# A change to a kernel

A Trainium2 kernel in Tile for eight cores. Each change is traced through the code before it is run; then its result is given, and at the end why.

## The inputs

From the reference program:

~~~python
D_MODEL = 1024
BATCH = 1
SEQ = 1024
DEPTH = 2
N_A_LAYERS = DEPTH // 2
N_B_LAYERS = DEPTH - N_A_LAYERS
CHUNK = 128
A_WIDTH = 2 * D_MODEL
A_GROUPS = 8
A_GROUP_CH = A_WIDTH // A_GROUPS
HEAD_DIM = 64
N_Q_HEADS = D_MODEL // HEAD_DIM
N_KV_HEADS = 4
Q_PER_KV = N_Q_HEADS // N_KV_HEADS
B_WIDTH = N_Q_HEADS * HEAD_DIM
KV_WIDTH = N_KV_HEADS * HEAD_DIM
WINDOW = 128
BLOCK = 128
EPS = 1e-6
kernel_name = "yoco_gmlp_swa_sink_hybrid"
_drawn_inputs = setup_float32
def setup_float32(seed: int = 0) -> dict:
    key = jax.random.key(0)
    ks = jax.random.split(key, 20)
    f32 = jnp.float32
    nrm = lambda k, shape, scale: jax.random.normal(k, shape, f32) * scale
    x = jax.random.normal(ks[0], (BATCH, SEQ, D_MODEL), f32)
    a_w_in = nrm(ks[1], (N_A_LAYERS, D_MODEL, 3 * A_WIDTH), D_MODEL ** -0.5)
    a_ln_g = 1.0 + nrm(ks[2], (N_A_LAYERS, A_WIDTH), 0.05)
    a_ln_b = nrm(ks[3], (N_A_LAYERS, A_WIDTH), 0.02)
    a_w_s = nrm(ks[4], (N_A_LAYERS, A_GROUPS, CHUNK, CHUNK), CHUNK ** -0.5)
    a_b_s = 1.0 + nrm(ks[5], (N_A_LAYERS, A_GROUPS, CHUNK), 0.1)
    a_w_out = nrm(ks[6], (N_A_LAYERS, A_WIDTH, D_MODEL), A_WIDTH ** -0.5)
    a_pre_g = 1.0 + nrm(ks[7], (N_A_LAYERS, D_MODEL), 0.05)
    a_post_g = 1.0 + nrm(ks[8], (N_A_LAYERS, D_MODEL), 0.05)
    kv_norm_g = 1.0 + nrm(ks[9], (D_MODEL,), 0.05)
    w_k = nrm(ks[10], (D_MODEL, KV_WIDTH), D_MODEL ** -0.5)
    w_v = nrm(ks[11], (D_MODEL, KV_WIDTH), D_MODEL ** -0.5)
    b_w_in = nrm(ks[12], (N_B_LAYERS, D_MODEL, 2 * B_WIDTH), D_MODEL ** -0.5)
    b_sinks = nrm(ks[13], (N_B_LAYERS, N_Q_HEADS), 0.5)
    b_w_out = nrm(ks[14], (N_B_LAYERS, B_WIDTH, D_MODEL), B_WIDTH ** -0.5)
    b_pre_g = 1.0 + nrm(ks[15], (N_B_LAYERS, D_MODEL), 0.05)
    b_post_g = 1.0 + nrm(ks[16], (N_B_LAYERS, D_MODEL), 0.05)
    return {"x": x, "a_w_in": a_w_in, "a_ln_g": a_ln_g, "a_ln_b": a_ln_b, "a_w_s": a_w_s,
            "a_b_s": a_b_s, "a_w_out": a_w_out, "a_pre_g": a_pre_g, "a_post_g": a_post_g,
            "kv_norm_g": kv_norm_g, "w_k": w_k, "w_v": w_v, "b_w_in": b_w_in, "b_sinks": b_sinks,
            "b_w_out": b_w_out, "b_pre_g": b_pre_g, "b_post_g": b_post_g}
def setup_float32(seed=0):
    import zlib
    import numpy as np
    out = dict(_drawn_inputs(seed))
    spreads = {}
    factors = {'a_ln_b': 5.672}
    for name, (base, spread) in spreads.items():
        noise = np.random.default_rng([zlib.crc32(name.encode()), seed]).standard_normal(out[name].shape)
        drawn = base * np.exp(spread * noise) if base else spread * noise
        out[name] = __import__('jax').numpy.asarray(drawn.astype(out[name].dtype))
    for name, factor in factors.items():
        out[name] = (out[name] * factor).astype(out[name].dtype)
    return out
def setup_inputs():
    return {k: jnp.asarray(v).astype(jnp.bfloat16) for k, v in setup_float32(0).items()}
~~~

## The kernel

This version passes the check below. Parts that the changes do not touch are left out, as marked.

~~~python
from contextlib import ExitStack
import numpy as np
import ml_dtypes
import concourse.bass as bass
from concourse import mybir
from concourse.libnrt import (
    PhysicalAddress,
    get_dma_mask_from_physical,
    logical_to_physical_core_id,
)
AF = mybir.ActivationFunctionType
ALU = mybir.AluOpType
AX = mybir.AxisListType
BF = mybir.dt.bfloat16
F32 = mybir.dt.float32
I16 = mybir.dt.int16
PE = mybir.EngineType.PE
POOL = mybir.EngineType.Pool
DVE = mybir.EngineType.DVE
ACT = mybir.EngineType.Activation
P = 128
D = 1024
KT = 8
EPS = 1e-6
DEPTH = 4
NH = 16
SLOPES = [2.0 ** (-8.0 * (h + 1) / NH) for h in range(NH)]
BIG = 1.0e30
def input_shard_spec():
    return {}
def _consts():
    t = np.arange(P)[:, None]
    c = np.arange(P)[None, :]
    ident = (t == c).astype(np.float32)
    triu = (t <= c).astype(np.float32)
    prevm = (c > t).astype(np.float32)
    base = np.concatenate([ident, triu, prevm], axis=1)
    near = np.where(c <= t, t - c, P + t - c).astype(np.float32)
    first = np.where(c <= t, t - c, BIG).astype(np.float32)
    d = np.stack([first, near])
    c0, c1 = 2.0 ** 0.5, 2.0
    rows = np.zeros((P, 4), np.float32)
    rows[:, 0] = 1.0 / c0
    rows[:, 1] = 1.0 / c1
    rows[0:64, 2] = -0.125 * c0
    rows[64:128, 2] = -0.125 * c1
    return base.astype(ml_dtypes.bfloat16), d.astype(ml_dtypes.bfloat16), rows
def kernel(tc, ins, outs):
# ... lines 49 to 55 left out
    out_d = outs[0]
# ... lines 57 to 59 left out
    notzero = nc.sync.snap((pid + 7) // 8, min_val=0, max_val=1)
# ... lines 61 to 66 left out
    ):
        pb_cm = tc.psum_pool(name="pb", bufs=4)
        pb = pb_cm.__enter__()
        st_peer = sp.tile([P, 4], F32, name="st_peer")
        y_recv = sp.tile([P, D], BF, name="y_recv")
        kv_prev = sp.tile([P, 768], BF, name="kv_prev")
        gath = [sp.tile([P, D], BF, name=f"gath{i}") for i in range(1, 8)]
        with tc.collective(
            replica_groups=[list(range(8))],
            shared_outs=[st_peer[:], y_recv[:], kv_prev[:]] + [g[:] for g in gath],
            sems=11,
        ) as cc:
            def send(slot, make, recv=None, acquire=()):
                for arm in tc.SwitchCoreId([POOL], n=256):
                    lg = arm.logical
                    rank = lg % 8
                    for dst_rank, dst_ap, src_ap in make(rank):
                        ph = logical_to_physical_core_id(
                            lg - rank + dst_rank, arm.node_id_4, trn_type="TRN2"
                        )
                        pa_ = PhysicalAddress.from_phys(ph)
                        mask = get_dma_mask_from_physical(int(arm) % 128, ph)
                        cc.remote_dma(
                            dst_ap,
                            src_ap,
                            remote_sem=cc.sems[slot],
                            pid=pa_.pnc,
                            routing_id=pa_.rid,
                            dma_engine_mask=mask,
                        )
                    inc = recv(rank)
                    if inc:
                        cc.wait_inc(cc.sems[slot], inc, acquire=list(acquire))
            def final_gather(fin):
                for arm in tc.SwitchCoreId([POOL], n=256):
                    lg = arm.logical
                    rank = lg % 8
                    if rank:
                        ph = logical_to_physical_core_id(
                            lg - rank, arm.node_id_4, trn_type="TRN2"
                        )
                        pa_ = PhysicalAddress.from_phys(ph)
                        cc.remote_dma(
                            gath[rank - 1][:],
                            fin[:],
                            remote_sem=cc.sems[3 + rank],
                            pid=pa_.pnc,
                            routing_id=pa_.rid,
                            dma_engine_mask=get_dma_mask_from_physical(int(arm) % 128, ph),
                        )
                    else:
                        for q in range(1, 8):
                            cc.wait_inc(
                                cc.sems[3 + q], n_eng(0, q), acquire=[gath[q - 1][:]]
                            )
            def n_eng(a, b):
                return 16 if (a // 4) == (b // 4) else 8
            x_all = x_d[0]
            def rows_of(idx):
                return x_all[bass.ds(idx * P, P), :]
            x_own = sp.tile([P, D], BF, name="x_own")
            x_peer = sp.tile([P, D], BF, name="x_peer")
            base = sp.tile([P, 3 * P], BF, name="base")
            nc.scalar.dma_start(out=base[:], in_=base_d[:, :])
            gr = sp.tile([32, P], BF, name="gr")
# ... lines 132 to 135 left out
            def ld(out, in_):
                inst = nc.sync.dma_start(out=out, in_=in_)
                ins_ = inst.ins
                if len(big) >= DEPTH:
                    tc.add_manual_dep(
# ... lines 141 to 148 left out
            wv = wp.tile([P, KT, D], BF, tag="w0", name="wv")
            wu = wp.tile([P, KT, D], BF, tag="w1", name="wu")
            wz = wp.tile([P, KT, D], BF, tag="w2", name="wz")
            w_in_k = w_in_d[0].rearrange("(k p) n -> p k n", p=P)
            def ld_v(k):
                nc.sync.dma_start(
                    out=wv[:, k, :],
                    in_=w_in_k[:, k, bass.ds(half * D + 2 * D, D)],
                )
# ... lines 158 to 172 left out
            ws = sp.tile([P, 4, P], BF, name="ws")
            brow = sp.tile([2, D], BF, name="brow")
            trow = sp.tile([2, 512], BF, name="trow")
            nc.gpsimd.memset(brow[:], 1.0)
            rows = sp.tile([P, 4], F32, name="rows")
# ... lines 178 to 189 left out
            def ld_u(f):
                ld(
                    wu[:, :, bass.ts(f, 256)],
                    w_in_k[:, :, bass.ds(half * D + f * 256, 256)],
                )
            def ld_z(f):
                ld(
                    wz[:, :, bass.ts(f, 256)],
                    w_in_k[:, :, bass.ds(half * D + 4 * D + f * 256, 256)],
                )
# ... lines 200 to 202 left out
            wo = wp.tile([P, KT, D], BF, name="wo")
# ... lines 204 to 206 left out
            gpa = sp.tile([P, D], BF, name="gpa")
            gpb = sp.tile([P, D], BF, name="gpb")
            ld(gpa[:], ins["a_post_g"][0].partition_broadcast(P))
            ld(gpb[:], ins["b_post_g"][0].partition_broadcast(P))
            wkv = wp.tile([P, KT, 512], BF, name="wkv")
# ... lines 212 to 217 left out
            dist = sp.tile([P, P], BF, name="dist")
            sink = sp.tile([P, NH], BF, name="sink")
# ... lines 220 to 224 left out
            wq = wp.tile([P, KT, D], BF, tag="w0", name="wq")
            wzb = wp.tile([P, KT, D], BF, tag="w1", name="wzb")
# ... lines 227 to 235 left out
            wob = wp.tile([P, KT, D], BF, tag="w2", name="wob")
            wob_k = ins["b_w_out"][0].rearrange("(k p) n -> p k n", p=P)
            def ld_wob(after):
                for k in range(KT):
                    first = nc.sync.dma_start(out=wob[:, k, :], in_=wob_k[:, k, :])
                    if k == 0:
                        tc.add_manual_dep(
                            first.ins,
                            after.name,
                            mybir.DependencyInfo(
                                mybir.DependencyClass.Sync, mybir.DependencyReason.DATA
                            ),
                            reason="leave the queues to the exchange",
                        )
# ... lines 250 to 252 left out
            neghalf = sp.tile([P, 2], F32, name="neghalf")
            nc.gpsimd.memset(neghalf[:], -0.5)
            ones_f = sp.tile([P, P], F32, name="ones_f")
            nc.gpsimd.memset(ones_f[:], 1.0)
            ones_b = sp.tile([P, 1], BF, name="ones_b")
# ... lines 258 to 260 left out
            ident_f = sp.tile([P, P], F32, name="ident_f")
            tiny = sp.tile([P, 4], F32, name="tiny")
            warm = sp.tile([P, 512], BF, name="warm")
            nc.vector.memset(warm[:], 0.0)
            nc.vector.memset(tiny[:], 0.0)
            nc.scalar.activation(tiny[:, 0:1], tiny[:, 1:2], AF.Gelu_apprx_tanh)
            def keep_warm(ps, n, cols=512):
                for _ in range(n):
                    nc.tensor.matmul(
                        ps,
                        warm[:, 0:P],
                        warm[:, 0:cols],
                        start=True,
                        stop=True,
                        skip_group_check=True,
                    )
            wm = pb.tile([P, 512], F32, tag="b", name="wm")
            keep_warm(wm[:], 7)
            gains = sp.tile([P, 32], F32, name="gains")
            gps = pb.tile([P, 32], BF, tag="b", name="gps")
# ... lines 281 to 283 left out
            ssx = sp.tile([P, 2], F32, name="ssx")
            rstd_x = sp.tile([P, 2], F32, name="rstd_x")
            msx = sp.tile([P, 2], F32, name="msx")
            xTg = sp.tile([P, KT, 2, P], BF, tag="xs", name="xTg")
            v_sb = [sp.tile([P, D], BF, name=f"v_sb{i}") for i in range(2)]
            vps = [
                [pa.tile([P, 512], F32, tag="ac"[i], name=f"vps{i}{c}") for c in range(2)]
                for i in range(2)
            ]
            def x_prep(i, xt):
                sq = rp.tile([P, D], BF, tag="sq", name="sq")
                nc.scalar.activation(sq[:], xt[:], AF.Square, accum_out=ssx[:, i : i + 1])
                for q in range(2):
                    xps = pb.tile([P, 4, P], BF, tag="b", name="xps")
# ... lines 298 to 305 left out
            def v_mm(k, i, c):
                nc.tensor.matmul(
                    vps[i][c][:],
                    xTg[:, k, i, :],
                    wv[:, k, bass.ts(c, 512)],
                    start=(k == 0),
                    stop=(k == KT - 1),
                )
            def v_k(k, i):
                for c in range(2):
                    v_mm(k, i, c)
# ... lines 317 to 321 left out
            ssxe = sp.tile([P, 1], F32, name="ssxe")
            nc.vector.tensor_scalar_add(ssxe[:], ssx[:, 0:1], D * EPS)
# ... lines 324 to 330 left out
            rbc = pb.tile([P, 2, P], F32, tag="b", name="rbc")
            for i in range(2):
                dg = rp.tile([P, P], F32, tag="dg", name="dg")
                nc.vector.tensor_scalar_mul(dg[:], ident_f[:], rstd_x[:, i : i + 1])
                nc.tensor.matmul(rbc[:, i, :], ones_f[:], dg[:], start=True, stop=True)
            hT = sp.tile([P, KT, 2, P], BF, tag="hh", name="hT")
# ... lines 337 to 345 left out
            gps2 = pb.tile([P, 32], BF, tag="b", name="gps2")
            nc.tensor.transpose(gps2[:, 0:32], gr[0:32, :], ident[0:32, 0:32])
            nc.vector.tensor_copy(gains[:, 8:32], gps2[:, 8:32])
            ghalf = sp.tile([P, 8], F32, name="ghalf")
# ... lines 350 to 352 left out
            wcT = sp.tile([P, 4, P], BF, name="wcT")
            wps = pb.tile([P, 4, P], BF, tag="b", name="wps")
# ... lines 355 to 359 left out
            stats = sp.tile([P, 2, 2, 6], F32, name="stats")
            st_own = sp.tile([P, 4], F32, name="st_own")
            st_send = sp.tile([P, 4], F32, name="st_send")
# ... lines 363 to 377 left out
            send(
                0,
                lambda r: [(r ^ 1, st_peer[:], st_send[:])],
                lambda r: 16,
                [st_peer[:]],
# ... lines 383 to 387 left out
            def uz_mm(w, f2, name):
                ps = pb.tile([P, 2, 256], F32, tag="b", name=name)
# ... lines 390 to 400 left out
            def u_part(f2):
                ups = uz_mm(wu, f2, "ups")
                u_sb = rp.tile([P, 2, 256], BF, tag="u_sb", bufs=4, name="u_sb")
                nc.scalar.activation(u_sb[:], ups[:], AF.Gelu_apprx_tanh)
                uzs[f2] = [u_sb]
            def z_part(f2):
                zps = uz_mm(wz, f2, "zps")
                t_sb = rp.tile([P, 2, 256], BF, tag="t_sb", name="t_sb")
                nc.scalar.activation(t_sb[:], zps[:], AF.Tanh, scale=0.5)
                a_sb = rp.tile([P, 2, 256], BF, tag="a_sb", bufs=4, name="a_sb")
                nc.vector.scalar_tensor_tensor(
                    a_sb[:], t_sb[:], 1.0, zps[:], ALU.add, ALU.mult
                )
                uzs[f2].append(a_sb)
            rps = pb.tile([1, 512], F32, tag="b", name="rps")
# ... lines 416 to 420 left out
            corr = sp.tile([P, KT, P], F32, tag="cf", name="corr")
            for q in range(2):
                cps = pb.tile([P, 4, P], F32, tag="b", name="cps")
# ... lines 424 to 434 left out
            st_m = sp.tile([P, 2], F32, name="st_m")
            st_d = sp.tile([P, 2], F32, name="st_d")
            st_v = sp.tile([P, 2], F32, name="st_v")
            ln_r = sp.tile([P, 2], F32, name="ln_r")
            ln_b = sp.tile([P, 2], F32, name="ln_b")
# ... lines 440 to 462 left out
            s_sb = sp.tile([P, KT, 2, P], BF, tag="xs", name="s_sb")
            def spatial(q):
                sps = pa.tile([P, 2, 2, P], F32, tag="a", name="sps")
# ... lines 466 to 485 left out
            y_t = [sp.tile([P, KT, P], BF, name=f"y_t{i}") for i in range(2)]
            def us_part(f2):
                us = rp.tile([P, 2, 256], BF, tag="us", name="us")
                nc.vector.tensor_tensor(
                    us[:],
                    uzs[f2][0][:],
                    s_sb[:, 2 * f2 : 2 * f2 + 2, :, :].rearrange("p j i t -> p j (i t)"),
                    ALU.mult,
                )
                uzs[f2].append(us)
            def y_part(f2, i):
                u_sb, a_sb, us = uzs[f2]
                nc.vector.tensor_tensor(
                    y_t[i][:, 2 * f2 : 2 * f2 + 2, :],
                    us[:, :, bass.ts(i, P)],
                    a_sb[:, :, bass.ts(i, P)],
                    ALU.mult,
                )
            def yprod(f2):
                us_part(f2)
                y_part(f2, 1)
# ... lines 507 to 525 left out
            distw = sp.tile([P, KT, P], BF, name="distw")
# ... lines 527 to 529 left out
            gpa32 = sp.tile([P, D], BF, name="gpa32")
            nc.vector.tensor_scalar_mul(gpa32[:], gpa[:], 32.0)
            gpb32 = sp.tile([P, D], BF, name="gpb32")
            nc.vector.tensor_scalar_mul(gpb32[:], gpb[:], 32.0)
            nsink = sp.tile([P, NH], F32, name="nsink")
            nc.vector.tensor_scalar_mul(nsink[:], sink[:], -1.0)
            lg = sp.tile([P, NH, P + 2], F32, name="lg")
            nc.vector.tensor_copy(lg[:, :, P], nsink[:])
            ppy = [pa.tile([P, 512], F32, tag="c", name=f"ppy{c}") for c in range(2)]
            cols = [(0, 512), (512, 256), (768, 256)]
            ssy = sp.tile([P, 4], F32, name="ssy")
            yg = sp.tile([P, D], BF, name="yg")
            y_out = sp.tile([P, D], BF, name="y_out")
            hps = [pb.tile([P, 4, P], F32, tag="b", name=f"hps{q}") for q in range(2)]
            def y_mm(ps, i, c0, n, fs, last):
                for f in fs:
                    nc.tensor.matmul(
                        ps[:, 0:n],
                        y_t[i][:, f, :],
                        wo[:, f, bass.ds(c0, n)],
                        start=(f == 0),
                        stop=(f == last),
                    )
# ... lines 553 to 556 left out
            nc.scalar.copy(y_out[:, 0:512], ppy[0][:])
            nc.vector.tensor_copy(y_out[:, 512:1024], ppy[1][:])
            send(1, lambda r: [(r ^ 1, y_recv[:], y_out[:])], lambda r: 16, [y_recv[:]])
            yps = [
                pa.tile([P, 512], F32, tag="a", name="yps0"),
                pa.tile([P, 512], F32, tag="a", name="yps1"),
                pa.tile([P, 512], F32, tag="c", name="yps2"),
            ]
            yap = [yps[i][:, 0:n] for i, (c0, n) in enumerate(cols)]
            def ss_part(ps, acc):
                n = ps.shape[1]
                sqy = rp.tile([P, 512], BF, tag="sq", name="sqy")
                nc.scalar.activation(sqy[:, 0:n], ps, AF.Square, accum_out=acc)
            def rms_pow(a, name):
                r = sp.tile([P, 1], F32, name=name)
                nc.gpsimd.tensor_tensor(r[:], a, neghalf[:, 0:1], ALU.pow)
                return r
            def g_part(dst, ps, g, c0):
                n = ps.shape[1]
                nc.vector.tensor_tensor(
                    dst[:, bass.ds(c0, n)], ps, g[:, bass.ds(c0, n)], ALU.mult
                )
            sums = sp.tile([P, 2, 3], F32, name="sums")
            def yy_part(i):
                c0, n = cols[i]
                junk = rp.tile([P, 512], BF, tag="sq", name="junk")
                nc.scalar.activation(
                    junk[:, 0:n], yg[:, bass.ds(c0, n)], AF.Square, accum_out=sums[:, 0, i : i + 1]
                )
            def xy_mul(i):
                c0, n = cols[i]
                xyp = rp.tile([P, 512], BF, tag="sqx", bufs=3, name="xyp")
                nc.vector.tensor_tensor(
                    xyp[:, 0:n], x_own[:, bass.ds(c0, n)], yg[:, bass.ds(c0, n)], ALU.mult
                )
                return xyp
            def xy_sum(i, xyp):
                c0, n = cols[i]
                junk = rp.tile([P, 512], BF, tag="sq", name="junk")
                nc.scalar.activation(
                    junk[:, 0:n], xyp[:, 0:n], AF.Copy, scale=2.0, accum_out=sums[:, 1, i : i + 1]
                )
            def y_add(i):
                c0, n = cols[i]
                nc.tensor.matmul(
                    yap[i], ident, y_recv[:, bass.ds(c0, n)], start=False, stop=True
                )
# ... lines 604 to 628 left out
            sya = sp.tile([P, 1], F32, name="sya")
# ... lines 630 to 634 left out
            dgy = sp.tile([P, P], BF, name="dgy")
            nc.vector.tensor_scalar_mul(dgy[:], ident, ry[:, 0:1])
            xyp1 = xy_mul(1)
            xyp2 = xy_mul(2)
            yy_part(2)
            xy_sum(1, xyp1)
            xy_sum(2, xyp2)
            keep = pb.tile([P, 512], F32, tag="b", name="keep")
# ... lines 643 to 655 left out
            hkq = sp.tile([P, 2, KT, P], BF, tag="hh", name="hkq")
            hTk = hkq[:, 0]
            hTq = hkq[:, 1]
            def hk_part(q):
                nc.vector.tensor_tensor(
                    hTk[:, q * 4 : q * 4 + 4, :],
                    hps[q][:],
                    gains[:, 16 + q * 4 : 20 + q * 4].unsqueeze(2).to_broadcast([P, 4, P]),
                    ALU.mult,
                )
            def hq_part(q):
                for j in range(4):
                    k = q * 4 + j
                    nc.scalar.activation(
                        hTq[:, k, :], hps[q][:, j, :], AF.Copy, scale=gains[:, 24 + k : 25 + k]
                    )
            hk_part(0)
            hk_part(1)
            hq_part(0)
            hq_part(1)
            ssh = sp.tile([P, 4], F32, name="ssh")
            nc.vector.tensor_reduce(ssh[:, 0:2], sums[:], AX.X, ALU.add)
            nc.vector.scalar_tensor_tensor(
                ssh[:, 2:3], ssh[:, 0:1], ry[:, 0:1], ssh[:, 1:2], ALU.mult, ALU.add
            )
            nc.vector.scalar_tensor_tensor(
                ssh[:, 3:4], ssh[:, 2:3], ry[:, 0:1], ssxe[:], ALU.mult, ALU.add
            )
            rh = rms_pow(ssh[:, 3:4], "rh")
            rh32 = sp.tile([P, 1], F32, name="rh32")
            nc.vector.tensor_scalar_mul(rh32[:], rh[:], 32.0)
            rh16 = sp.tile([P, 1], F32, name="rh16")
            nc.vector.tensor_scalar_mul(rh16[:], rh[:], 16.0)
            kps2 = pa.tile([P, 256], F32, tag="a", name="kps2")
            vps2 = pa.tile([P, 256], F32, tag="a", name="vps2")
            for q in range(2):
                for c, ps in enumerate((kps2, vps2)):
                    for k in range(4 * q, 4 * q + 4):
                        nc.tensor.matmul(
                            ps[:],
                            hTk[:, k, :],
                            wkv[:, k, bass.ts(c, 256)],
                            start=(k == 0),
                            stop=(k == KT - 1),
                        )
            kv = sp.tile([P, 768], BF, name="kv")
            nc.vector.tensor_scalar_mul(
                kv[:, 0:512].rearrange("p (j u d) -> p j u d", j=4, u=2),
                kps2[:]
                .rearrange("p (j d) -> p j d", j=4)
                .unsqueeze(2)
                .to_broadcast([P, 4, 2, 64]),
                rh32[:, 0:1],
            )
            v_copy = nc.scalar.activation(
                kv[:, 512:768], vps2[:], AF.Copy, scale=rh32[:, 0:1]
            )
            ld_wob(v_copy.ins)
            send(
                3,
                lambda r: [((r + 1) % 8, kv_prev[:], kv[:])],
                lambda r: n_eng(r, (r + 7) % 8),
                [kv_prev[:]],
            )
            rhi = sp.tile([P, 1], F32, name="rhi")
            nc.vector.reciprocal(rhi[:], rh32[:])
            srh = sp.tile([P, 2], F32, name="srh")
            nc.vector.tensor_scalar_mul(srh[:], rows[:, 0:2], rh32[:, 0:1])
            dist_r = sp.tile([P, KT, P], F32, tag="xs", name="dist_r")
# ... lines 725 to 731 left out
            h1 = sp.tile([P, D], F32, tag="cf", name="h1")
            def h1_part(c):
                nc.vector.scalar_tensor_tensor(
                    h1[:, bass.ts(c, 512)],
                    yg[:, bass.ts(c, 512)],
                    ry[:, 0:1],
                    x_own[:, bass.ts(c, 512)],
                    ALU.mult,
                    ALU.add,
                )
            qT = sp.tile([P, KT, P], BF, name="qT")
            def q_mm(b, qps, js):
                for j in js:
                    p = b * 4 + j
                    for k in range(KT):
                        nc.tensor.matmul(
                            qps[:, j, :],
                            wq[:, k, bass.ts(p, P)],
                            hTq[:, k, :],
                            start=(k == 0),
                            stop=(k == KT - 1),
                        )
            def q_out(b, qps, j0, n):
                nc.scalar.activation(
                    qT[:, b * 4 + j0 : b * 4 + j0 + n, :],
                    qps[:, j0 : j0 + n, :],
                    AF.Copy,
                    scale=rows[:, 2:3],
                )
            kT = sp.tile([P, 4, 2, P], BF, name="kT")
            vd = sp.tile([P, 256], BF, name="vd")
            def kt_part(src, u):
                kps = pa.tile([P, 4, P], BF, tag="a", name="kps")
                for j in range(4):
                    nc.tensor.transpose(kps[:, j, :], src[:, bass.ts(j, P)], ident)
                nc.vector.tensor_copy(kT[:, :, u, :], kps[:])
            sz = sp.tile([P, NH, 64], BF, name="sz")
            def z_mm(c, zp, ks):
                for k in ks:
                    nc.tensor.matmul(
                        zp[:],
                        hTq[:, k, :],
                        wzb[:, k, bass.ts(c, 512)],
                        start=(k == 0),
                        stop=(k == KT - 1),
                    )
            tzs = {}
            def z_tanh(c, zp):
                tzs[c] = rp.tile([P, 512], BF, tag="tz", name="tz")
                nc.scalar.activation(tzs[c][:], zp[:], AF.Tanh, scale=rh16[:, 0:1])
            def z_out(c, zp, a=0, b=8):
                nc.vector.scalar_tensor_tensor(
                    sz[:, c * 8 + a : c * 8 + b, :].rearrange("p h d -> p (h d)"),
                    tzs[c][:, 64 * a : 64 * b],
                    1.0,
                    zp[:, 64 * a : 64 * b],
                    ALU.add,
                    ALU.mult,
                )
            negm = sp.tile([P, NH], F32, name="negm")
            den = sp.tile([P, NH], F32, name="den")
            rr = sp.tile([P, NH], F32, name="rr")
            pm_mask = prevm.bitcast(I16).unsqueeze(1).to_broadcast([P, 2, P])
            y2 = sp.tile([P, D], BF, name="y2")
            y2T = sp.tile([P, KT, P], BF, name="y2T")
            pexp = sp.tile([P, NH, P + 2], BF, name="pexp")
            szr = sp.tile([P, NH, 64], BF, name="szr")
# ... lines 799 to 801 left out
            def att_qk(j):
                att = [
                    pt.tile([P, 2, 2, P], F32, tag="t", name=f"att{par}") for par in range(2)
                ]
                for i in range(2):
                    for par in range(2):
                        ps = slice(par * 64, par * 64 + 64)
                        nc.tensor.matmul(
                            att[par][:, i, :, :].rearrange("p u t -> p (u t)"),
                            qT[ps, 2 * j + i, :],
                            kT[ps, j, :, :].rearrange("p u t -> p (u t)"),
                            start=True,
                            stop=True,
                            skip_group_check=True,
                        )
                return att
            def att_cp(att):
                for a in att:
                    nc.vector.copy_predicated(a[:, :, 0, :], pm_mask, a[:, :, 1, :])
            def att_min(j, att, n):
                i, par = n // 2, n % 2
                h = 4 * j + n
                nc.vector.tensor_tensor_reduce(
                    lg[:, h, 0:P],
                    att[par][:, i, 0, :],
                    dist_r[:, 2 * j + i, :],
                    srh[:, par : par + 1],
                    nsink[:, h : h + 1],
                    ALU.add,
                    ALU.min,
                    negm[:, h : h + 1],
                )
            def att_exp(h):
                nc.scalar.activation(
                    pexp[:, h, 0 : P + 1],
                    lg[:, h, 0 : P + 1],
                    AF.Exp,
                    bias=negm[:, h : h + 1],
                    scale=-1.0,
                    accum_out=den[:, h : h + 1],
                )
            def att_soft(j, att):
                for n in range(4):
                    att_min(j, att, n)
                for n in range(4):
                    att_exp(4 * j + n)
            def att_rr(h0, n=4):
                hb = slice(h0, h0 + n)
                nc.vector.reciprocal(rr[:, hb], den[:, hb])
            def att_sz(h0, n=4):
                hb = slice(h0, h0 + n)
                nc.gpsimd.tensor_tensor(
                    szr[:, hb, :],
                    sz[:, hb, :],
                    rr[:, hb].unsqueeze(2).to_broadcast([P, n, 64]),
                    ALU.mult,
                )
            def att_pt(h0, n=4, ptp=None):
                if ptp is None:
                    ptp = pa.tile([P, 4, P], BF, tag="c", name="ptp")
                for i in range(n):
                    nc.tensor.transpose(ptp[:, i, :], pexp[:, h0 + i, 0:P], ident)
                pTs[h0] = ptp
            def att_pte(h0, copy, n=4):
                pT = rp.tile([P, 4, P], BF, tag="pT", bufs=4, name="pT")
                copy(pT[:, 0:n, :], pTs[h0][:, 0:n, :])
                pTs[h0] = pT
            def att_mask(h0, eng, n=4):
                pTo = rp.tile([P, 4, P], BF, tag="pTo", bufs=4, name="pTo")
                eng.tensor_tensor(
                    pTo[:, 0:n, :],
                    pTs[h0][:, 0:n, :],
                    triu.unsqueeze(1).to_broadcast([P, n, P]),
                    ALU.mult,
                )
                pTs[h0] = (pTs[h0], pTo)
            def att_o(h0, n=4, ot=None):
                pT, pTo = pTs[h0]
                j = h0 // 4
                if ot is None:
                    ot = pa.tile([P, 512], F32, tag="c", name="ot")
                ops = ot[:, 0:256].rearrange("p (h d) -> p h d", h=4)
                for i in range(n):
                    nc.tensor.matmul(
                        ops[:, i, :],
                        pT[:, i, :],
                        kv_prev[:, 512 + j * 64 : 576 + j * 64],
                        start=(i == 0),
                        stop=False,
                        skip_group_check=True,
                    )
                for i in range(n):
                    nc.tensor.matmul(
                        ops[:, i, :],
                        pTo[:, i, :],
                        vd[:, j * 64 : j * 64 + 64],
                        start=False,
                        stop=True,
                        skip_group_check=True,
                    )
                pTs[h0] = ot
            def att_y(h0, n=4):
                nc.vector.scalar_tensor_tensor(
                    y2[:, 64 * h0 : 64 * (h0 + n)],
                    pTs[h0][:, 0 : 64 * n],
                    rh16[:, 0:1],
                    szr[:, h0 : h0 + n, :].rearrange("p h d -> p (h d)"),
                    ALU.mult,
                    ALU.mult,
                )
            def att_yT(h0, n=4):
                k0, m = h0 // 2, n // 2
                tps = pTs[h0][:, 256:384].bitcast(BF).rearrange("p (i t) -> p i t", i=2)
                for i in range(m):
                    nc.tensor.transpose(tps[:, i, :], y2[:, bass.ts(k0 + i, P)], ident)
                pTs[h0] = tps
            def att_yTe(h0, n=4, copy=nc.scalar.copy):
                k0, m = h0 // 2, n // 2
                copy(y2T[:, k0 : k0 + m, :], pTs[h0][:, 0:m, :])
            zout = []
            def out_mm(h0, n=4):
                if not zout:
                    zout.append(pa.tile([P, 512], F32, tag="a", name="zout0")[:])
                    zout.append(pt.tile([P, 512], F32, tag="t", name="zout1")[:])
                for c in range(2):
                    for k in range(h0 // 2, (h0 + n) // 2):
                        nc.tensor.matmul(
                            zout[c],
                            y2T[:, k, :],
                            wob[:, k, bass.ts(c, 512)],
                            start=(k == 0),
                            stop=(k == KT - 1),
                        )
            qps0 = pa.tile([P, 4, P], F32, tag="c", name="qps")
            q_mm(0, qps0, (0, 1))
            q_mm(0, qps0, (2, 3))
            q_out(0, qps0, 0, 4)
            h1_part(0)
            kt_part(kv, 0)
            qps1 = pa.tile([P, 4, P], F32, tag="c", name="qps")
            kt_part(kv_prev, 1)
            nc.gpsimd.tensor_tensor(vd[:], kv[:, 512:768], kv_prev[:, 512:768], ALU.subtract)
            q_mm(1, qps1, (0,))
            att0 = att_qk(0)
            att_cp(att0)
# ... lines 947 to 950 left out
            zp0 = pa.tile([P, 512], F32, tag="a", name="zp")
# ... lines 952 to 967 left out
            zp1 = pa.tile([P, 512], F32, tag="a", name="zp")
# ... lines 969 to 972 left out
            z_mm(1, zp1, range(4, 8))
# ... lines 974 to 980 left out
            att_pte(8, nc.scalar.copy)
            att_mask(8, nc.gpsimd)
            att_yTe(0)
            att_cp(att3)
# ... lines 985 to 987 left out
            att_exp(12)
            att_exp(13)
            z_tanh(1, zp1)
            att_exp(14)
            att_exp(15)
            zout.append(pa.tile([P, 512], F32, tag="a", name="zout0")[:])
            zout.append(pt.tile([P, 512], F32, tag="t", name="zout1")[:])
            att_o(4, 4, pt.tile([P, 512], F32, tag="t", name="ot"))
            out_mm(0)
            att_y(4)
            pt12 = pt.tile([P, 4, P], BF, tag="t", name="ptp")
# ... lines 999 to 1001 left out
            att_pte(12, nc.scalar.copy, 2)
            z_out(1, zp1, 0, 4)
            att_sz(8)
            z_out(1, zp1, 4, 8)
            att_yTe(4, 4, nc.vector.tensor_copy)
            att_rr(12)
            att_sz(12)
            pt14 = pt.tile([P, 4, P], BF, tag="t", name="ptp")
# ... lines 1010 to 1018 left out
            att_o(14, 2, pa.tile([P, 512], F32, tag="a", name="ot"))
# ... lines 1020 to 1026 left out
            out_mm(12, 2)
            out_mm(14, 2)
            h1_part(1)
            sso = sp.tile([P, 2], F32, name="sso")
            og = sp.tile([P, D], BF, name="og")
            ss_part(zout[0], sso[:, 0:1])
            g_part(og, zout[0], gpb32, 0)
            ss_part(zout[1], sso[:, 1:2])
            soa = sp.tile([P, 1], F32, name="soa")
# ... lines 1036 to 1038 left out
            ro = rms_pow(soa[:], "ro")
            g_part(og, zout[1], gpb32, 512)
            fin = sp.tile([P, D], BF, name="fin")
            for c in range(2):
                nc.vector.scalar_tensor_tensor(
                    fin[:, bass.ts(c, 512)],
# ... lines 1045 to 1050 left out
            final_gather(fin)
            nc.sync.dma_start(out=out_d[0, 0:P, :], in_=fin[:], cond=(1 - notzero))
            for r in (1, 2, 4, 5, 6, 3, 7):
                nc.sync.dma_start(
                    out=out_d[0, r * P : (r + 1) * P, :],
                    in_=gath[r - 1][:],
                    cond=(1 - notzero),
                )
            order.__exit__(None, None, None)
~~~

## The check

Each version is built for the chip and then run in the instruction-level simulator with its race detector on. The run must end, and the outputs must be finite and agree with the reference within bounds. A version can fail by a data race, a semaphore race, a deadlock, NaN or inf, wrong values, a read of memory that it has not written, or a refusal by the build. The simulator fills memory that was never written with NaN and refuses most reads of bytes that still belong to an earlier tile. Tile gives a tile its slot at its first write; tiles of one tag take their slots in the order in which the code first writes them, while other ready work may be reordered; a deadlock over slots is found when the kernel is built.

## Change 1, to the kernel above

~~~diff
--- before.py
+++ after.py
@@ -26,6 +26,7 @@
 NH = 16
 SLOPES = [2.0 ** (-8.0 * (h + 1) / NH) for h in range(NH)]
 BIG = 1.0e30
+ARRIVAL = (1, 2, 4, 5, 6, 3, 7)
 def input_shard_spec():
     return {}
 def _consts():
@@ -69,14 +70,18 @@
         pb = pb_cm.__enter__()
         st_peer = sp.tile([P, 4], F32, name="st_peer")
         y_recv = sp.tile([P, D], BF, name="y_recv")
-        kv_prev = sp.tile([P, 768], BF, name="kv_prev")
-        gath = [sp.tile([P, D], BF, name=f"gath{i}") for i in range(1, 8)]
+        k_prev = sp.tile([P, 256], BF, name="k_prev")
+        v_prev = sp.tile([P, 256], BF, name="v_prev")
+        gath = [
+            [sp.tile([P, 512], BF, name=f"gath{i}{c}") for c in range(2)] for i in range(1, 8)
+        ]
         with tc.collective(
             replica_groups=[list(range(8))],
-            shared_outs=[st_peer[:], y_recv[:], kv_prev[:]] + [g[:] for g in gath],
-            sems=11,
+            shared_outs=[st_peer[:], y_recv[:], k_prev[:], v_prev[:]]
+            + [g[:] for gg in gath for g in gg],
+            sems=18,
         ) as cc:
-            def send(slot, make, recv=None, acquire=()):
+            def send(slot, make, recv):
                 for arm in tc.SwitchCoreId([POOL], n=256):
                     lg = arm.logical
                     rank = lg % 8
@@ -94,10 +99,9 @@
                             routing_id=pa_.rid,
                             dma_engine_mask=mask,
                         )
-                    inc = recv(rank)
-                    if inc:
-                        cc.wait_inc(cc.sems[slot], inc, acquire=list(acquire))
-            def final_gather(fin):
+                    for slot_, inc, ap in recv(rank):
+                        cc.wait_inc(cc.sems[slot_], inc, acquire=[ap])
+            def final_gather(fin, c):
                 for arm in tc.SwitchCoreId([POOL], n=256):
                     lg = arm.logical
                     rank = lg % 8
@@ -107,17 +111,17 @@
                         )
                         pa_ = PhysicalAddress.from_phys(ph)
                         cc.remote_dma(
-                            gath[rank - 1][:],
+                            gath[rank - 1][c][:],
                             fin[:],
-                            remote_sem=cc.sems[3 + rank],
+                            remote_sem=cc.sems[3 + 7 * c + rank],
                             pid=pa_.pnc,
                             routing_id=pa_.rid,
                             dma_engine_mask=get_dma_mask_from_physical(int(arm) % 128, ph),
                         )
                     else:
-                        for q in range(1, 8):
+                        for q in ARRIVAL:
                             cc.wait_inc(
-                                cc.sems[3 + q], n_eng(0, q), acquire=[gath[q - 1][:]]
+                                cc.sems[3 + 7 * c + q], n_eng(0, q), acquire=[gath[q - 1][c][:]]
                             )
             def n_eng(a, b):
                 return 16 if (a // 4) == (b // 4) else 8
@@ -320,7 +324,7 @@
             nc.vector.tensor_scalar(msx[:], ssx[:], 1.0 / D, EPS, ALU.mult, ALU.add)
             nc.gpsimd.tensor_tensor(rstd_x[:], msx[:], neghalf[:], ALU.pow)
             ssxe = sp.tile([P, 1], F32, name="ssxe")
-            nc.vector.tensor_scalar_add(ssxe[:], ssx[:, 0:1], D * EPS)
+            nc.vector.tensor_copy(ssxe[:], msx[:, 0:1])
             v_k(1, 0)
             v_k(0, 1)
             v_k(1, 1)
@@ -378,8 +382,7 @@
             send(
                 0,
                 lambda r: [(r ^ 1, st_peer[:], st_send[:])],
-                lambda r: 16,
-                [st_peer[:]],
+                lambda r: [(0, 16, st_peer[:])],
             )
             for i in range(2):
                 sti = stats[:, i, :, :].rearrange("p c s -> p (c s)")
@@ -556,7 +559,7 @@
             y_mm(ppy[1], 1, 512, 512, range(6, 8), 7)
             nc.scalar.copy(y_out[:, 0:512], ppy[0][:])
             nc.vector.tensor_copy(y_out[:, 512:1024], ppy[1][:])
-            send(1, lambda r: [(r ^ 1, y_recv[:], y_out[:])], lambda r: 16, [y_recv[:]])
+            send(1, lambda r: [(r ^ 1, y_recv[:], y_out[:])], lambda r: [(1, 16, y_recv[:])])
             yps = [
                 pa.tile([P, 512], F32, tag="a", name="yps0"),
                 pa.tile([P, 512], F32, tag="a", name="yps1"),
@@ -581,7 +584,11 @@
                 c0, n = cols[i]
                 junk = rp.tile([P, 512], BF, tag="sq", name="junk")
                 nc.scalar.activation(
-                    junk[:, 0:n], yg[:, bass.ds(c0, n)], AF.Square, accum_out=sums[:, 0, i : i + 1]
+                    junk[:, 0:n],
+                    yg[:, bass.ds(c0, n)],
+                    AF.Square,
+                    scale=1.0 / 32.0,
+                    accum_out=sums[:, 0, i : i + 1],
                 )
             def xy_mul(i):
                 c0, n = cols[i]
@@ -594,7 +601,24 @@
                 c0, n = cols[i]
                 junk = rp.tile([P, 512], BF, tag="sq", name="junk")
                 nc.scalar.activation(
-                    junk[:, 0:n], xyp[:, 0:n], AF.Copy, scale=2.0, accum_out=sums[:, 1, i : i + 1]
+                    junk[:, 0:n],
+                    xyp[:, 0:n],
+                    AF.Copy,
+                    scale=2.0 / D,
+                    accum_out=sums[:, 1, i : i + 1],
+                )
+            def xy_reduce(i):
+                c0, n = cols[i]
+                xyp = rp.tile([P, 512], BF, tag="sqx", bufs=3, name="xyp")
+                nc.vector.tensor_tensor_reduce(
+                    xyp[:, 0:n],
+                    x_own[:, bass.ds(c0, n)],
+                    yg[:, bass.ds(c0, n)],
+                    2.0 / D,
+                    0.0,
+                    ALU.mult,
+                    ALU.add,
+                    sums[:, 1, i : i + 1],
                 )
             def y_add(i):
                 c0, n = cols[i]
@@ -634,11 +658,9 @@
             xy_sum(0, xyp0)
             dgy = sp.tile([P, P], BF, name="dgy")
             nc.vector.tensor_scalar_mul(dgy[:], ident, ry[:, 0:1])
-            xyp1 = xy_mul(1)
-            xyp2 = xy_mul(2)
             yy_part(2)
-            xy_sum(1, xyp1)
-            xy_sum(2, xyp2)
+            xy_reduce(1)
+            xy_reduce(2)
             keep = pb.tile([P, 512], F32, tag="b", name="keep")
             keep_warm(keep[:], 6)
             for q in range(2):
@@ -670,55 +692,47 @@
                         hTq[:, k, :], hps[q][:, j, :], AF.Copy, scale=gains[:, 24 + k : 25 + k]
                     )
             hk_part(0)
-            hk_part(1)
             hq_part(0)
-            hq_part(1)
             ssh = sp.tile([P, 4], F32, name="ssh")
             nc.vector.tensor_reduce(ssh[:, 0:2], sums[:], AX.X, ALU.add)
+            hk_part(1)
+            hq_part(1)
             nc.vector.scalar_tensor_tensor(
                 ssh[:, 2:3], ssh[:, 0:1], ry[:, 0:1], ssh[:, 1:2], ALU.mult, ALU.add
             )
             nc.vector.scalar_tensor_tensor(
                 ssh[:, 3:4], ssh[:, 2:3], ry[:, 0:1], ssxe[:], ALU.mult, ALU.add
             )
-            rh = rms_pow(ssh[:, 3:4], "rh")
-            rh32 = sp.tile([P, 1], F32, name="rh32")
-            nc.vector.tensor_scalar_mul(rh32[:], rh[:], 32.0)
-            rh16 = sp.tile([P, 1], F32, name="rh16")
-            nc.vector.tensor_scalar_mul(rh16[:], rh[:], 16.0)
+            rh32 = rms_pow(ssh[:, 3:4], "rh32")
             kps2 = pa.tile([P, 256], F32, tag="a", name="kps2")
             vps2 = pa.tile([P, 256], F32, tag="a", name="vps2")
-            for q in range(2):
-                for c, ps in enumerate((kps2, vps2)):
-                    for k in range(4 * q, 4 * q + 4):
-                        nc.tensor.matmul(
-                            ps[:],
-                            hTk[:, k, :],
-                            wkv[:, k, bass.ts(c, 256)],
-                            start=(k == 0),
-                            stop=(k == KT - 1),
-                        )
-            kv = sp.tile([P, 768], BF, name="kv")
-            nc.vector.tensor_scalar_mul(
-                kv[:, 0:512].rearrange("p (j u d) -> p j u d", j=4, u=2),
-                kps2[:]
-                .rearrange("p (j d) -> p j d", j=4)
-                .unsqueeze(2)
-                .to_broadcast([P, 4, 2, 64]),
-                rh32[:, 0:1],
-            )
-            v_copy = nc.scalar.activation(
-                kv[:, 512:768], vps2[:], AF.Copy, scale=rh32[:, 0:1]
-            )
+            for c, ps in enumerate((kps2, vps2)):
+                for k in range(KT):
+                    nc.tensor.matmul(
+                        ps[:],
+                        hTk[:, k, :],
+                        wkv[:, k, bass.ts(c, 256)],
+                        start=(k == 0),
+                        stop=(k == KT - 1),
+                    )
+            k_own = sp.tile([P, 256], BF, name="k_own")
+            v_own = sp.tile([P, 256], BF, name="v_own")
+            nc.vector.tensor_scalar_mul(k_own[:], kps2[:], rh32[:, 0:1])
+            send(2, lambda r: [((r + 1) % 8, k_prev[:], k_own[:])], lambda r: [])
+            rh16 = sp.tile([P, 1], F32, name="rh16")
+            nc.vector.tensor_scalar_mul(rh16[:], rh32[:], 0.5)
+            rhi = sp.tile([P, 1], F32, name="rhi")
+            nc.vector.reciprocal(rhi[:], rh32[:])
+            v_copy = nc.vector.tensor_scalar_mul(v_own[:], vps2[:], rh32[:, 0:1])
             ld_wob(v_copy.ins)
             send(
                 3,
-                lambda r: [((r + 1) % 8, kv_prev[:], kv[:])],
-                lambda r: n_eng(r, (r + 7) % 8),
-                [kv_prev[:]],
-            )
-            rhi = sp.tile([P, 1], F32, name="rhi")
-            nc.vector.reciprocal(rhi[:], rh32[:])
+                lambda r: [((r + 1) % 8, v_prev[:], v_own[:])],
+                lambda r: [
+                    (2, n_eng(r, (r + 7) % 8), k_prev[:]),
+                    (3, n_eng(r, (r + 7) % 8), v_prev[:]),
+                ],
+            )
             srh = sp.tile([P, 2], F32, name="srh")
             nc.vector.tensor_scalar_mul(srh[:], rows[:, 0:2], rh32[:, 0:1])
             dist_r = sp.tile([P, KT, P], F32, tag="xs", name="dist_r")
@@ -763,7 +777,11 @@
             def kt_part(src, u):
                 kps = pa.tile([P, 4, P], BF, tag="a", name="kps")
                 for j in range(4):
-                    nc.tensor.transpose(kps[:, j, :], src[:, bass.ts(j, P)], ident)
+                    nc.tensor.transpose(
+                        kps[:, j, :],
+                        src[:, bass.ts(j, 64)].unsqueeze(1).to_broadcast([P, 2, 64]),
+                        ident,
+                    )
                 nc.vector.tensor_copy(kT[:, :, u, :], kps[:])
             sz = sp.tile([P, NH, 64], BF, name="sz")
             def z_mm(c, zp, ks):
@@ -885,7 +903,7 @@
                     nc.tensor.matmul(
                         ops[:, i, :],
                         pT[:, i, :],
-                        kv_prev[:, 512 + j * 64 : 576 + j * 64],
+                        v_prev[:, bass.ts(j, 64)],
                         start=(i == 0),
                         stop=False,
                         skip_group_check=True,
@@ -919,11 +937,11 @@
                 k0, m = h0 // 2, n // 2
                 copy(y2T[:, k0 : k0 + m, :], pTs[h0][:, 0:m, :])
             zout = []
-            def out_mm(h0, n=4):
+            def out_mm(h0, n=4, cs=(0, 1)):
                 if not zout:
                     zout.append(pa.tile([P, 512], F32, tag="a", name="zout0")[:])
                     zout.append(pt.tile([P, 512], F32, tag="t", name="zout1")[:])
-                for c in range(2):
+                for c in cs:
                     for k in range(h0 // 2, (h0 + n) // 2):
                         nc.tensor.matmul(
                             zout[c],
@@ -934,13 +952,14 @@
                         )
             qps0 = pa.tile([P, 4, P], F32, tag="c", name="qps")
             q_mm(0, qps0, (0, 1))
-            q_mm(0, qps0, (2, 3))
+            h1_part(0)
+            kt_part(k_own, 0)
+            q_mm(0, qps0, (2,))
+            kt_part(k_prev, 1)
+            q_mm(0, qps0, (3,))
             q_out(0, qps0, 0, 4)
-            h1_part(0)
-            kt_part(kv, 0)
             qps1 = pa.tile([P, 4, P], F32, tag="c", name="qps")
-            kt_part(kv_prev, 1)
-            nc.gpsimd.tensor_tensor(vd[:], kv[:, 512:768], kv_prev[:, 512:768], ALU.subtract)
+            nc.gpsimd.tensor_tensor(vd[:], v_own[:], v_prev[:], ALU.subtract)
             q_mm(1, qps1, (0,))
             att0 = att_qk(0)
             att_cp(att0)
@@ -970,7 +989,7 @@
             att_pt(4)
             att_o(0)
             att3 = att_qk(3)
-            z_mm(1, zp1, range(4, 8))
+            z_mm(1, zp1, range(4, 6))
             att_rr(4)
             att_pte(4, nc.vector.tensor_copy)
             att_mask(4, nc.gpsimd)
@@ -978,6 +997,7 @@
             att_y(0)
             att_pt(8)
             att_yT(0)
+            z_mm(1, zp1, range(6, 8))
             att_pte(8, nc.scalar.copy)
             att_mask(8, nc.gpsimd)
             att_yTe(0)
@@ -985,11 +1005,9 @@
             att_rr(8)
             for n in range(4):
                 att_min(3, att3, n)
-            att_exp(12)
-            att_exp(13)
             z_tanh(1, zp1)
-            att_exp(14)
-            att_exp(15)
+            for n in range(4):
+                att_exp(12 + n)
             zout.append(pa.tile([P, 512], F32, tag="a", name="zout0")[:])
             zout.append(pt.tile([P, 512], F32, tag="t", name="zout1")[:])
             att_o(4, 4, pt.tile([P, 512], F32, tag="t", name="ot"))
@@ -999,11 +1017,11 @@
             att_pt(12, 2, pt12)
             att_o(8)
             att_yT(4)
-            att_pte(12, nc.scalar.copy, 2)
             z_out(1, zp1, 0, 4)
             att_sz(8)
             z_out(1, zp1, 4, 8)
             att_yTe(4, 4, nc.vector.tensor_copy)
+            att_pte(12, nc.scalar.copy, 2)
             att_rr(12)
             att_sz(12)
             pt14 = pt.tile([P, 4, P], BF, tag="t", name="ptp")
@@ -1024,36 +1042,39 @@
             att_yTe(12, 2)
             att_yT(14, 2)
             att_yTe(14, 2)
-            out_mm(12, 2)
-            out_mm(14, 2)
+            for c in range(2):
+                out_mm(12, 4, (c,))
             h1_part(1)
             sso = sp.tile([P, 2], F32, name="sso")
             og = sp.tile([P, D], BF, name="og")
             ss_part(zout[0], sso[:, 0:1])
+            ss_part(zout[1], sso[:, 1:2])
             g_part(og, zout[0], gpb32, 0)
-            ss_part(zout[1], sso[:, 1:2])
             soa = sp.tile([P, 1], F32, name="soa")
             nc.vector.tensor_scalar(
                 soa[:], sso[:, 0:1], sso[:, 1:2], D * EPS, ALU.add, ALU.add
             )
             ro = rms_pow(soa[:], "ro")
             g_part(og, zout[1], gpb32, 512)
-            fin = sp.tile([P, D], BF, name="fin")
+            fin = [sp.tile([P, 512], BF, name=f"fin{c}") for c in range(2)]
             for c in range(2):
                 nc.vector.scalar_tensor_tensor(
-                    fin[:, bass.ts(c, 512)],
+                    fin[c][:],
                     og[:, bass.ts(c, 512)],
                     ro[:, 0:1],
                     h1[:, bass.ts(c, 512)],
                     ALU.mult,
                     ALU.add,
                 )
-            final_gather(fin)
-            nc.sync.dma_start(out=out_d[0, 0:P, :], in_=fin[:], cond=(1 - notzero))
-            for r in (1, 2, 4, 5, 6, 3, 7):
+                final_gather(fin[c], c)
                 nc.sync.dma_start(
-                    out=out_d[0, r * P : (r + 1) * P, :],
-                    in_=gath[r - 1][:],
-                    cond=(1 - notzero),
-                )
+                    out=out_d[0, 0:P, bass.ts(c, 512)], in_=fin[c][:], cond=(1 - notzero)
+                )
+            for c in range(2):
+                for r in ARRIVAL:
+                    nc.sync.dma_start(
+                        out=out_d[0, r * P : (r + 1) * P, bass.ts(c, 512)],
+                        in_=gath[r - 1][c][:],
+                        cond=(1 - notzero),
+                    )
             order.__exit__(None, None, None)
~~~

### Trace

1. The diff, hunk by hunk.
 - `ARRIVAL` is a new constant tuple.
 - `kv_prev` [128,768] becomes `k_prev` and `v_prev` [128,256]. `gath` becomes 7×2 tiles [128,512]. `sems` goes from 11 to 18.
 - `send` takes triples (slot, increment, ap). `final_gather` takes `c` and uses semaphore `3 + 7*c + rank`.
 - `ssxe` copies `msx[:, 0:1]`.
 - Slots 0 and 1 use the new `recv` form.
 - `yy_part` and `xy_sum` are rescaled. `xy_reduce` is new and serves columns 1 and 2.
 - `hk_part(1)` and `hq_part(1)` move after the reduce. `rh` is gone and `rh32` comes straight from the pow.
 - The K and V matmuls (tag "a") run one after the other. `k_own` and `v_own` replace `kv`. K goes out on slot 2, V on slot 3.
 - `kt_part` transposes a broadcast source. `att_o` and `vd` use the new names.
 - `q_mm`, `kt_part`, `z_mm`, `att_exp`, `att_pte(12)` and `out_mm` are reordered.
 - `fin` becomes two tiles, with two gathers and split output DMAs.

2. Semaphore indices. Slots 0 to 3 serve the sends. The gather uses 4 to 10 for c=0 (3+0+1 to 3+0+7) and 11 to 17 for c=1 (3+7+1 to 3+7+7). The largest is 17, and `sems=18` covers 0 to 17. No index is shared. Within one index a core receives a single transfer, so no different increments can meet one wait.

3. Does slot 2 lose its wait? `send(2, ..., lambda r: [])` issues only the remote DMA. The following `send(3, ...)` waits for `(2, n_eng(r, (r + 7) % 8), k_prev[:])` and then `(3, ..., v_prev[:])`. For r=0 the sender is 7, so 8. For r=1 the sender is 0, so 16. For r=4 the sender is 3, so 8. For r=7 the sender is 6, so 16. The old code used the same function for the same sender. `kt_part(k_prev, 1)` and `vd` come after both acquires in the code, so each read has an ordered writer.

4. Can the ring of waits stall? Every rank issues K, then V, then waits on Pool. V needs `v_own`, which needs `vps2` on PE and `rh32`. `rh32` is a Pool pow placed before both sends. `v_own` is now written by VectorE, with nothing ahead of it that needs a received K. PE reaches `kt_part(k_prev, 1)` only after the kv matmuls. No rank needs a neighbour's K or V in order to send its own, so the ring clears.

5. Arithmetic of the norm. Formerly rh = (Σx² + 2ryΣxy + ry²Σy² + D·EPS)^-0.5, and rh32 was 32 times that. Now `scale=1.0 / 32.0` inside Square gives Σy²/1024. Both cross-term forms use `2.0 / D`. `msx` is Σx²/D + EPS. The pow therefore acts on the old argument divided by 1024, which yields 32·rh. `rh16` becomes 0.5·rh32, the same 16·rh. `rstd_x` is a separate tile, so `msx` is not overwritten by the pow.

6. `xy_reduce` arguments. `att_min` passes scale, start value, op0, op1 and accumulator in that order, giving (att + dist)·srh with a minimum starting from `nsink`. The new call gives (x·yg)·2/D, summed from 0.0 into `sums[:, 1, i:i+1]`, which is F32. The two SBUF inputs both start in partition 0, so the quadrant hazard of the Trainium skill's "VectorE: DVE Perf Modes" page does not arise. All six cells of `sums` need writers. Row 0 gets column 2 from the printed `yy_part(2)`; its columns 0 and 1 lie in the omitted lines, and the diff does not alter calls there. Row 1 gets column 0 from `xy_sum(0, xyp0)`, columns 1 and 2 from the reduces.

7. `hps` is read by VectorE and ScalarE in one bank: `hk_part(0)`, then `hq_part(0)`. Would that collide? Tile's bank tracking serializes any same-bank pair of two engines within a tensor. The moved pair for q=1 has the same form. The waits are kept.

8. Broadcast transpose. The source `src[:, bass.ts(j, 64)].unsqueeze(1).to_broadcast([P, 2, 64])` has 128 free elements [k_j, k_j], so the output rows 0–63 and 64–127 both hold k_jᵀ. The old duplicate through `u=2` gave the same contents, and `att_qk` reads both halves. The output `kps[:, j, :]` is [128,128] bf16, an even unit-step run at byte 256·j, so pairs fall in aligned words. As an operand, dim 0 is one row and the later dims step 0 and 1, which the "SBUF — State Buffer" page's encoding (start, step and count pairs) can carry. The Trainium skill does not say that a zero step is barred on TensorE; a builder shape check on a three-dimensional source remains the unproved point.

9. PSUM slots around the projection. Tag "a" takes `kps2`, `vps2`, then `kps` for own K, then `kps` for previous K. Their predecessors are freed by the `k_own` and `v_own` multiplies, neither of which waits on a later PE write. Tag "c" keeps `qps0` then `qps1`, and `q_out(0)` still precedes `qps1`. `qps0` holds four sequential groups in one bank; j=2 has stopped before j=3 sets its start, and the transposes between them go to other banks. A start clears written-bits, not data, so finished sums survive.

10. `z_mm(1, zp1)`: k=4,5, then k=6,7 after `att_yT(0)`. Steps 0 to 3 are in omitted, unchanged lines. Other PE writes in between go to `ptp` and `ot`, different tiles and hence different banks. `stop` at k=7 precedes `z_tanh(1, zp1)`. The group stays intact.

11. `att_pte(12)` now comes after `att_yTe(4, ...)`, before `pt14` is taken. None of the lines it crosses reads `pTs[12]`, and the "t" and "pT" first-write order is unchanged. `out_mm(12, 4, (c,))` covers k=6,7 for c=0, then c=1: the same four products as before, with stop at 7. The `zout` readers follow. `ss_part(zout[1])` before `g_part(zout[0])` touches separate banks and separate `sso` columns.

12. Final gather. Trip c=0 writes `fin[0]`, sends it to `gath[rank-1][0]`, and rank 0 waits on semaphores 4–10. Trip c=1 writes `fin[1]` on VectorE, which does not depend on Pool's wait; semaphores 11–17 follow. Ranks 1–7 never wait, so rank 0 cannot be starved. `fin[:]` inside the function is the passed [128,512] tile and matches the destination. Output: two column ranges 0–511 and 512–1023, rows 0–127 from `fin`, the others from `gath` for r in all seven entries of `ARRIVAL`. Coverage is complete. Each `gath` read follows its acquire in the code; on other ranks the condition is false.

13. Space: received K/V goes from 1536 to 1024 bytes per partition, own K/V likewise, and `gath` and `fin` keep their totals. SBUF use shrinks. `att_o` reads `v_prev[:, bass.ts(j, 64)]`, with j=3 giving 192–255, inside 256. `vd` is SBUF-only on Pool, which is legal.

14. Weighing. Nothing followed leads to a failure. The riskiest new access is the read of `k_prev`, whose send carries no wait of its own; the slot-2 `wait_inc` with `acquire` in `send(3, ...)` closes it. The residue is the builder's acceptance of the broadcast transpose source. The forecast is that the version should pass.

Verdict before the run: it passes the check (chance of passing: 84 in 100).

### Result

The version was refused by the build.

~~~text
AssertionError: matmul: the stationary operand (lhsT) lowers to [[256, 128], [0, 2], [1, 64]], which must be a [K, M] pattern with exactly one free dimension (got 3 dims including the partition dim); slice or rearrange lhsT so its free dims merge (the compiler back end: "RHS AP can only have one free dimension")
~~~

## Trying a fix

Step 8 left this check unproved. The message's [[256, 128], [0, 2], [1, 64]] is the source in `kt_part`: 128 partitions of the 256-column `k_own` or `k_prev`, two copies at step 0, then 64 elements. A transpose passes its source as lhsT, which may have only one free dimension, and steps 0 and 1 cannot merge. The line with `.to_broadcast([P, 2, 64])` set it off. A repair must supply 128 contiguous columns per j while keeping the sent tile at 256 columns. Duplicating locally inside `kt_part` mends both calls; a VectorE copy may carry the broadcast, as the old `kv` write did. No other printed matmul or transpose has a broadcast stationary source.

~~~diff
--- before.py
+++ after.py
@@ -776,11 +776,15 @@
             vd = sp.tile([P, 256], BF, name="vd")
             def kt_part(src, u):
+                kd = sp.tile([P, 512], BF, tag="kd", name="kd")
+                nc.vector.tensor_copy(
+                    kd[:].rearrange("p (j u d) -> p j u d", j=4, u=2),
+                    src[:]
+                    .rearrange("p (j d) -> p j d", j=4)
+                    .unsqueeze(2)
+                    .to_broadcast([P, 4, 2, 64]),
+                )
                 kps = pa.tile([P, 4, P], BF, tag="a", name="kps")
                 for j in range(4):
-                    nc.tensor.transpose(
-                        kps[:, j, :],
-                        src[:, bass.ts(j, 64)].unsqueeze(1).to_broadcast([P, 2, 64]),
-                        ident,
-                    )
+                    nc.tensor.transpose(kps[:, j, :], kd[:, bass.ts(j, P)], ident)
                 nc.vector.tensor_copy(kT[:, :, u, :], kps[:])
             sz = sp.tile([P, NH, 64], BF, name="sz")
~~~

Each transpose now reads one unit-step run of 128 columns, [k_j, k_j], so the shape check is met and `kT` keeps its contents. The `kd` tag likely has one slot of 1024 bytes, which equals what the narrower K and V tiles freed. The second copy waits for the first four transposes and for the arrival of `k_prev`, after this core's sends, so no cycle forms. What remains is a fault in the reordered remainder that the refusal hid. Chance of passing: 84 in 100.

The patched version passed the check.

The run confirms that a dense 128-column source meets the builder's rule; the patched version was not run on a chip. The try says that a repair must supply 128 contiguous columns, which is stricter than the message: it asks for exactly one free dimension and says nothing of its step. The patch cures the fault for the check and keeps the 256-column sends. It gives up 1024 bytes per partition, if `kd` has one slot, a guess at left-out lines, and adds a VectorE copy before each set of transposes. Own K could instead be duplicated straight from `kps2`; for the patch's 128-column transposes `k_prev` would still need its copy. No run tested the other hunks alone.

## Why change 1 failed

A PE transpose is built as a matmul whose stationary operand is the data, and this builder wants that operand to have exactly one free dimension. The rule comes from the message. Before the change, the VectorE write `kv[:, 0:512].rearrange("p (j u d) -> p j u d", j=4, u=2)` made the duplicate, and `kt_part` passed the dense slice `src[:, bass.ts(j, P)]`.

On a chip. The build refuses this version, so no program exists and nothing reaches a chip.

The trace in hindsight. Step 8 went wrong. It reached the exact operand, then argued that an encoding of start, step and count pairs "can carry" it, and left the builder's shape check as unproved. What was assumed is that the general tensor layout of the SBUF page also holds for a stationary operand. The printed code gave cause for doubt: stationary operands such as `hTk[:, k, :]`, `warm[:, 0:P]` and `pexp[:, h0 + i, 0:P]` each have one free dimension, while the other `to_broadcast` views in the printed lines are all VectorE or Pool inputs. The TensorE page of the Trainium skill adds that a transpose is a matmul with the data as one operand, which makes the data's shape a matmul question. Step 14 named the builder's acceptance as the residue, yet ranked the `k_prev` wait as riskiest.

Step 4 also speaks of ranks that wait "on Pool", and step 12 of "Pool's wait". A `wait_inc` holds no engine by default; later accesses of the acquired buffers wait. Both conclusions stand. Step 2 says that no different increments can meet one wait, which is false: the arms announce 8 or 16 on slots 2 and 3, and a reader of `k_prev` or `v_prev` after the join waits for the largest, 16, with the smaller arms padded up to it. That does no harm here.

To carry over. When a change feeds a broadcast or rearranged view to a PE transpose or as a matmul's lhsT (`perf_mode=DoubleRow` with its 3D AP aside), write out its [step, count] pairs and check that the free dims merge into one, since this builder refuses more.
